# A change to a kernel

A Trainium2 kernel in raw Bass. Each change is traced through the code before it is run; then its result is given, and at the end why.

## The inputs

From the reference program:

~~~python
D_MODEL = 1024
BATCH = 1
SEQ = 128
DEPTH = 2
DEC_BATCH = 1
DEC_SEQ = 512
PAST_LEN = 128
GRID_W = 64
N_MIXERS = 2
N_ATTN_LAYERS = (DEPTH + N_MIXERS - 1) // N_MIXERS
N_SSD_LAYERS = DEPTH // N_MIXERS
N_HEADS = 16
N_KV_HEADS = 4
HEAD_DIM = D_MODEL // N_HEADS
KV_REP = N_HEADS // N_KV_HEADS
ROPE_THETA = 10000.0
Q_BLOCK = 128
SSD_EXPAND = 2
D_INNER = SSD_EXPAND * D_MODEL
SSD_HEAD_DIM = 64
SSD_HEADS = D_INNER // SSD_HEAD_DIM
SSD_GROUPS = 4
SSD_REP = SSD_HEADS // SSD_GROUPS
D_STATE = 128
D_CONV = 5
CHUNK = 128
CONV_DIM = D_INNER + 2 * SSD_GROUPS * D_STATE
IN_PROJ_DIM = D_INNER + CONV_DIM + 2 * SSD_HEADS
N_EXPERTS = 16
N_EXPERT_GROUPS = 4
EXPERTS_PER_GROUP = N_EXPERTS // N_EXPERT_GROUPS
TOP_K = 2
D_FF_EXPERT = D_MODEL // 4
EPS = 1e-6
kernel_name = "hybrid_gqa_ssd_moe_diffusion_step"
F32 = jnp.float32
~~~

The reference program's inputs, by name, type and shape:

~~~text
x_prompt: float32 [1, 128, 1024]
x_sample: float32 [1, 512, 1024]
c: float32 [1, 1024]
c_ctx: float32 [1024]
cache_k: float32 [1, 1, 128, 4, 64]
cache_v: float32 [1, 1, 128, 4, 64]
state_ssm: float32 [1, 1, 2, 32, 64, 128]
mod_w: float32 [2, 1024, 6144]
mod_b: float32 [2, 6144]
norm1_g: float32 [2, 1024]
norm2_g: float32 [2, 1024]
attn_w_qkv: float32 [1, 1024, 1536]
attn_q_norm_g: float32 [1, 64]
attn_k_norm_g: float32 [1, 64]
attn_w_o: float32 [1, 1024, 1024]
ssd_in_proj: float32 [1, 1024, 5184]
ssd_conv_w: float32 [1, 5, 3072]
ssd_conv_b: float32 [1, 3072]
ssd_dt_bias: float32 [1, 2, 32]
ssd_a_log: float32 [1, 2, 32]
ssd_d: float32 [1, 32]
ssd_norm_g: float32 [1, 2048]
ssd_out_proj: float32 [1, 2048, 1024]
router_w: float32 [1024, 16]
router_b: float32 [16]
expert_w_gate: float32 [2, 16, 1024, 256]
expert_w_up: float32 [2, 16, 1024, 256]
expert_w_down: float32 [2, 16, 256, 1024]
~~~

## The kernel

This version passes the check below. Parts that the changes do not touch are left out, as marked.

~~~python
import math
import numpy as np
import concourse.bass as bass
from concourse import mybir
from contextlib import ExitStack
F32 = mybir.dt.float32
I32 = mybir.dt.int32
U32 = mybir.dt.uint32
ALU = mybir.AluOpType
ACT = mybir.ActivationFunctionType
AX = mybir.AxisListType
P = 128
D = 1024
KD = D // P
SEQ, DEC = 128, 512
TOK = SEQ + DEC
NT = TOK // P
PAST = 128
GRID_W = 64
NH, NKV, HD = 16, 4, 64
QK = (NH + NKV) * HD
DI = 2048
SH, SG, SP, SN = 32, 4, 64, 128
# ... lines 24 to 29 left out
PG = 1024
T_ID, T_UP, T_LOW, T_GT, T_LT, T_ONE = (i * P for i in range(6))
T_COS = 6 * P
T_SIN = T_COS + (NT - 1) * HD
# ... lines 34 to 36 left out
T_END = T_SUM + 2
# ... lines 38 to 40 left out
    for at, m in ((T_ID, r == c), (T_UP, r <= c), (T_LOW, r >= c), (T_GT, r > c), (T_LT, r < c), (T_ONE, r >= 0)):
# ... lines 42 to 58 left out
        self.eng, self.sem, self.n = eng, sem, 0
# ... lines 60 to 63 left out
def backbone(nc, x_prompt, x_sample, c, c_ctx, cache_k, cache_v, state_ssm, mod_w, mod_b, norm1_g, norm2_g,
# ... lines 65 to 67 left out
    mod_d = nc.dram_tensor("mod_rows", (2, 2, 2, 3, D), F32, kind="Internal").ap()
    ctx = ExitStack()
    with ctx:
        def sb(name, shape, dt=F32):
            return ctx.enter_context(nc.sbuf_tensor(name, shape, dt))
        def sem(name):
            return ctx.enter_context(nc.semaphore(name))
# ... lines 75 to 77 left out
        tab = sb("tab", [P, T_END])
        ps = ctx.enter_context(nc.psum_tensor("ps", [P, 8, 512], F32))
        psf = ps[:, :, :].rearrange("p b n -> p (b n)")
        def page(at, n, parts=P):
            a = int(at * PG)
            return mem[0:parts, a:a + n]
        ident = tab[:, T_ID:T_ID + P]
        X = page(0, NT * D).rearrange("p (t n) -> p t n", t=NT)
        HT = page(5, KD * TOK).rearrange("p (k n) -> p k n", k=KD)
        WS = [page(10 + 4 * i, 4 * PG).rearrange("p (k n) -> p k n", k=KD) for i in range(3)]
        MB_ROWS = 3 * KD
# ... lines 89 to 97 left out
        small = sb("small", [P, NT * 2 * SH])
# ... lines 99 to 102 left out
        JUNK, G = page(39, D), page(40, D)
        ssq = sb("ssq", [P, 8])
        V = page(34, 6 * 256).rearrange("p (t n) -> p t n", t=6)
# ... lines 106 to 108 left out
        QF = page(39.25, D)
        KDUP = page(40.25, 512).rearrange("p (g two d) -> p g two d", g=NKV, two=2)
        KDC = page(49, 512).rearrange("p (g two d) -> p g two d", g=NKV, two=2)
        KOUT = page(49.5, 256)
        QT = page(41, 8 * TOK).rearrange("p (m n) -> p m n", m=8)
# ... lines 114 to 126 stand in the diff
        zeros = page(49.75, 256)
        route = page(41, 2048)
        def cut(at, *shape):
            v = route[:, at:at + math.prod(shape)]
            return v if len(shape) == 1 else v.rearrange("p (a b) -> p a b", a=shape[0]) if len(shape) == 2 \
# ... lines 132 to 155 left out
        XT = page(44, NT * 512).rearrange("p (t n) -> p t n", t=NT)
        BT, CT = page(46.5, TOK), page(47.125, TOK)
        BK = page(47.75, NT * P).rearrange("p (t n) -> p t n", t=NT)
# ... lines 159 to 173 left out
        CW = page(17.5, 144).rearrange("p (c j) -> p c j", j=6)
# ... lines 175 to 180 left out
        DTB, AROW = page(32, 64), page(32, 128)[:, 64:128]
# ... lines 182 to 190 left out
        s_init, s_x = sem("s_init"), sem("s_x")
        s_condT, s_condS, s_condZ = sem("s_condT"), sem("s_condS"), sem("s_condZ")
        s_w = sems("s_w", 3)
        s_wused = sems("s_wused", 3)
        s_mc, s_mt, s_mrow = sem("s_mc"), sem("s_mt"), sem("s_mrow")
        s_ms, s_mturn, s_mcols = sem("s_ms"), sem("s_mturn"), sem("s_mcols")
        s_apd, s_apa = sem("s_apd"), sem("s_apa")
        s_modst = sems("s_modst", 2)
        s_mb = sems("s_mb", 4)
        o_dve, o_act, o_pool = sem("o_dve"), sem("o_act"), sem("o_pool")
        s_amod = sem("s_amod")
        s_ss, s_var, s_sd = sem("s_ss"), sem("s_var"), sem("s_sd")
        s_hm, s_h, s_ht, s_hT = sem("s_hm"), sem("s_h"), sem("s_ht"), sem("s_hT")
# ... lines 204 to 213 stand in the diff
        (s_wx, s_wbc, s_raw, s_ip, s_u, s_c0, s_cv, s_sl, s_tx, s_txe, s_rt, s_rte, s_xsd, s_st, s_ste, s_fs, s_cb,
         s_cbm, s_E, s_M, s_xs, s_yd, s_yo, s_y, s_D, s_pad) = (sem(n) for n in (
            "s_wx s_wbc s_raw s_ip s_u s_c0 s_cv s_sl s_tx s_txe s_rt s_rte s_xsd s_st s_ste s_fs s_cb "
            "s_cbm s_E s_M s_xs s_yd s_yo s_y s_D s_pad").split())
        s_fso = sems("s_fso", 2)
        s_sub = sems("s_sub", 2)
        s_cst = sem("s_cst")
        s_cq = sems("s_cq", 2)
        s_z, s_zs, s_yz, s_yq, s_ryv, s_ryd, s_yt, s_yte = (
            sem(n) for n in "s_z s_zs s_yz s_yq s_ryv s_ryd s_yt s_yte".split())
        s_op2, s_om, s_xadd, s_out = sem("s_op2"), sem("s_om"), sem("s_xadd"), sem("s_out")
# ... lines 225 to 227 left out
        def moe_sems():
            names = "logit score sel pos slot sc xt xtc gu silu act at atc dn ycopy np all".split()
            m = {n: sem(f"s_e_{n}") for n in names}
            for n in "lgu ldn lxg yst gat".split():
                m[n] = sems(f"s_e_{n}", 2)
            m["x2"], m["wa"], m["wg"] = sem("s_x2"), sem("s_wa"), sem("s_wg")
# ... lines 234 to 242 left out
        def _(sp):
            sp.dma_start(tab[:, :], consts).then_inc(s_init, 16)
# ... lines 245 to 248 left out
            sp.dma_start(X[:, 0, :], x_prompt[0]).then_inc(s_x, 16)
            sp.dma_start(X[:, 1:NT, :], x_sample[0].rearrange("(t p) n -> p t n", p=P)).then_inc(s_x, 16)
            wv = [mod_w[l].rearrange("(k p) (b n) -> b p k n", p=P, n=512) for l in range(2)]
            with sp.Fori(0, 2) as i:
                for j in range(3):
                    sp.wait_ge(s_wused[j], i + 1)
                    sp.dma_start(WS[j], wv[0][i * 3 + j]).then_inc(s_w[j], 16)
            for j in range(3):
                sp.wait_ge(s_wused[j], 3)
                sp.dma_start(WS[j], w_qkv[0].rearrange("(k p) (j n) -> j p k n", p=P, j=3)[j]).then_inc(s_w[j], 16)
# ... lines 259 to 273 stand in the diff
            sp.dma_start(RW[:, :, :], router_w.rearrange("(k p) e -> p k e", p=P)).then_inc(s_rw, 16)
            sp.dma_start(RB[:, :], router_b.partition_broadcast(P)).then_inc(s_rw, 16)
            def expert_loads(l):
                sp.wait_ge(ES["np"], l + 1)
                done = 0 if l == 0 else sp.value_load(npi[0:1, 0:1], min_val=1, max_val=MAXT // 2)
                pairs = sp.value_load(npi[0:1, l:l + 1], min_val=1, max_val=MAXT // 2)
                if l == 0:
                    sp.wait_ge(s_op, NT)
# ... lines 282 to 284 left out
                with sp.Fori(0, pairs) as i:
                    turn = i + done
                    e = [sp.value_load(eoti[0:1, bass.ds(i * 2 + j, 1)], min_val=0, max_val=NE - 1) for j in range(2)]
                    for j in range(2):
                        sp.wait_ge(ES["gu"], turn * 2 + j + 1)
                        sp.dma_start(WS[j][:, :, 0:FF], gv[e[j]]).then_inc(ES["lgu"][j], 16)
                        sp.dma_start(WS[j][:, :, FF:2 * FF], uv[e[j]]).then_inc(ES["lgu"][j], 16)
                        if j == 0:
                            sp.wait_ge(ES["sc"], 2 * NT * 16 * (l + 1))
                            for m in range(2):
                                sp.wait_ge(ES["xt"], turn * 2 + m + 1)
# ... lines 296 to 351 left out
        def _(pe):
# ... lines 353 to 366 left out
            def mod_chunk(j, n):
                pe.wait_ge(s_mcols, n + 1)
                for k in range(KD):
                    q = 32 * (k % 4)
                    last = nc.tensor.matmul(ps[q:q + 32, 7, :], CONDP[:, k, :], WS[j][:, k, :], start=(k < 4), stop=(k >= 4))
                last.then_inc(s_wused[j], 1)
            def mod_turn():
                for m in range(4):
                    last = nc.tensor.matmul(ps[:, 7, 2 * m:2 * m + 2], MS[:, m * P:(m + 1) * P], tab[:, T_SUM:T_END],
                                            start=True, stop=True)
                last.then_inc(s_mturn, 1)
            def mod_rows(q0, q1, n):
                pe.wait_ge(s_mc, n)
                for cc in range(2):
                    last = nc.tensor.transpose(ps[0:(q1 - q0) * MB_ROWS, 6, cc * P:(cc + 1) * P],
                                               MODC[:, cc, q0 * MB_ROWS:q1 * MB_ROWS], ident)
                last.then_inc(s_mt, 1)
# ... lines 384 to 394 left out
            def turn_heads(t):
                src = [QF[:, 0:512], QF[:, 512:1024], KDUP[:, :, :, :].rearrange("p g two d -> p (g two d)")]
                if t == NT:
                    pe.wait_ge(s_kv, 48)
                    src = [KDC[:, :, :, :].rearrange("p g two d -> p (g two d)")]
                else:
                    pe.wait_ge(s_qf, t + 1)
                for r, s in enumerate(src):
                    m = 3 * t + r
                    if m >= 2:
                        pe.wait_ge(s_tqe, m - 1)
                    for a in range(4):
                        last = nc.tensor.transpose(ps[:, 6 + m % 2, a * P:(a + 1) * P], s[:, a * P:(a + 1) * P], ident)
                    last.then_inc(s_tq, 1)
            for j in range(3):
                pe.wait_ge(s_w[j], 3 * 16)
# ... lines 411 to 413 left out
            pe.wait_ge(s_mrow, 1)
            for t in range(NT):
# ... lines 416 to 418 left out
                for j in range(3):
                    for k in range(KD):
                        last = nc.tensor.matmul(ps[:, 3 * (t % 2) + j, :], HT[:, k, t * P:(t + 1) * P], WS[j][:, k, :],
                                                start=(k == 0), stop=(k == KD - 1))
                last.then_inc(s_qkv, 1)
                if t >= 1:
# ... lines 425 to 481 stand in the diff
            for n, j in enumerate((0, 2)):
                pe.wait_ge(s_w[j], 64)
# ... lines 484 to 518 stand in the diff
                pe.wait_ge(s_rw, 32)
                for t in range(NT):
                    pe.wait_ge(s_hT, nn * NT + t + 1)
                    for k in range(KD):
                        last = nc.tensor.matmul(ps[:, 4, t * NE:(t + 1) * NE], HT[:, k, t * P:(t + 1) * P], RW[:, k, :],
# ... lines 524 to 526 left out
                ones = tab[:, T_ONE:T_ONE + P]
                before = tab[:, T_LT:T_LT + P]
# ... lines 529 to 539 left out
                with pe.Fori(0, pairs) as i:
                    turn = i + done
# ... lines 542 to 603 left out
            with pe.Fori(0, SG) as g:
                pe.wait_ge(s_zs, g * 5 + 1)
                for st in range(8):
# ... lines 607 to 621 left out
                    if st == 2 or st >= 4:
# ... lines 623 to 630 left out
                        src = CVT[a % 2] if a > 0 else BT
# ... lines 632 to 692 left out
            for t in range(NT):
                for b in range(2):
# ... lines 695 to 697 left out
                        pe.wait_ge(s_yte, n - 1)
                    for k in range(KD):
                        last = nc.tensor.transpose(psf[:, b * 1024 + k * P:b * 1024 + (k + 1) * P],
                                                   Y[:, t, (b * KD + k) * P:(b * KD + k + 1) * P], ident)
                    last.then_inc(s_yt, 1)
# ... lines 703 to 712 stand in the diff
                    if n >= 4:
                        pe.wait_ge(s_om, n - 3)
                    if n == 0:
                        pe.wait_ge(s_y, SG * 5 + 1)
# ... lines 717 to 724 left out
        def _(act):
# ... lines 726 to 729 left out
            def norm_squares(nn):
# ... lines 731 to 734 left out
                nc.scalar.activation(ssq[:, 5:6], ssq[:, 0:1], ACT.Copy).then_inc(s_ss, 1)
                act.wait_ge(s_var, nn + 1)
                nc.scalar.activation(ssq[:, 0:NT], ssq[:, 0:NT], ACT.Sqrt).then_inc(s_sd, 1)
            def norm_columns(nn):
                for t in range(NT):
                    n = nn * NT + t
                    act.wait_ge(s_ht, n + 1)
                    nc.scalar.activation(HT[:, :, t * P:(t + 1) * P],
                                         psf[:, (n % 2) * 1024:(n % 2) * 1024 + 1024].rearrange("p (k n) -> p k n", k=KD),
                                         ACT.Copy).then_inc(s_hT, 1)
# ... lines 745 to 751 left out
            def mod_rows_out(q0, q1, n):
                act.wait_ge(s_mt, n)
                rows = (q1 - q0) * MB_ROWS
                nc.scalar.activation(MROW[0:rows], ps[0:rows, 6, 0:2 * P].rearrange("b (c n) -> b c n", c=2), ACT.Copy)\
                    .then_inc(s_mrow, 1)
# ... lines 757 to 759 left out
            nc.scalar.activation(COLS0, ps[:, 7, 0:P], ACT.Copy).then_inc(s_condS, 1)
            norm_squares(0)
            norm_columns(0)
            act.wait_ge(s_hT, NT)
# ... lines 764 to 771 stand in the diff
                    nc.scalar.activation(d, ps[:, 6 + m % 2, :].rearrange("p (a n) -> p a n", a=4), ACT.Copy)\
                        .then_inc(s_tqe, 1)
            for t in range(NT):
                b = 3 * (t % 2) * 512
                act.wait_ge(s_qkv, t + 1)
                nc.scalar.activation(SQ, psf[:, b:b + QK], ACT.Square).then_inc(s_sq, 1)
                nc.scalar.activation(V[:, t, :], psf[:, b + QK:b + QK + 256], ACT.Copy).then_inc(s_v, 1)
                act.wait_ge(s_varq, t + 1)
                nc.scalar.activation(rs[:, :], rs[:, :], ACT.Sqrt).then_inc(s_sdq, 1)
# ... lines 781 to 805 stand in the diff
                    act.wait_ge(s_x1, l * NT + t + 1)
                    order(nc.scalar.activation(SQX, X[:, t, :], ACT.Square, accum_out=ssq[:, t:t + 1]))
                nc.scalar.activation(ssq[:, 5:6], ssq[:, 0:1], ACT.Copy).then_inc(s_ss, 1)
                act.wait_ge(s_var, nn + 1)
# ... lines 810 to 817 left out
                with act.Fori(0, pairs) as i:
                    turn = i + done
                    for j in range(2):
                        act.wait_ge(ES["xt"], turn * 2 + j + 3)
                        nc.scalar.activation(XGT[j], psf[:, j * 1024:(j + 1) * 1024].rearrange("p (k n) -> p k n", k=KD),
                                             ACT.Copy).then_inc(ES["xtc"], 1)
                    for j in range(2):
                        act.wait_ge(ES["gu"], turn * 2 + j + 3)
                        nc.scalar.activation(SG_[j], ps[:, 4 + j, 0:FF], ACT.Silu).then_inc(ES["silu"], 1)
                    for j in range(2):
                        act.wait_ge(ES["at"], turn * 2 + j + 2)
                        nc.scalar.activation(AT[j], psf[:, j * 1024:j * 1024 + FF], ACT.Copy).then_inc(ES["atc"], 1)
# ... lines 830 to 870 left out
            with act.Fori(0, SG) as g:
                act.wait_ge(s_D, g * 5 + 1)
                for st in range(9):
                    if st < 6:
# ... lines 875 to 882 left out
                        nc.scalar.activation(AC2[st % 2], U[st % 2][:, 2:2 + AW], ACT.Identity,
                                             scale=CW[:, bass.ds(ch, 1), 2:3].rearrange("p a b -> p (a b)"),
                                             bias=CW[:, bass.ds(ch, 1), 5:6].rearrange("p a b -> p (a b)")).then_inc(s_c0, 1)
                    if 1 <= st <= 6:
# ... lines 887 to 890 left out
                        dst = (BT, CT)[a] if a < 2 else CVT[a % 2]
                        nc.scalar.activation(dst[:, SEQ:TOK], AC2[a % 2][:, 0:DEC], ACT.Silu)
                        nc.scalar.activation(dst[:, 0:SEQ], AC2[a % 2][:, DEC + 2:DEC + 2 + SEQ], ACT.Silu).then_inc(s_sl, 1)
                    if st == 3 or 5 <= st:
                        a = st - 3
                        act.wait_ge(s_tx, g * 5 + max(a - 1, 0) + 1)
                        dst = XT[:, :, (a - 2) * P:(a - 1) * P] if a > 0 else BK
# ... lines 898 to 909 left out
                def square(t):
                    act.wait_ge(s_yz, g * 5 + t + 2)
                    act.wait_ge(s_yq, g * 5 + t + 1)
                    nc.scalar.activation(ZS[t % 2], Y[:, t, bass.ds(g * 512, 512)], ACT.Square,
                                         accum_out=ssy[:, t, bass.ds(g, 1)]).then_inc(s_yq, 1)
# ... lines 915 to 929 left out
        def _(dve):
# ... lines 931 to 933 left out
            def norm_rows(nn):
                half = nn % 2
# ... lines 936 to 954 left out
            def mod_product(j, n, used):
                dve.wait_ge(s_wused[j], used)
                nc.vector.tensor_copy(MS, ps[:, 7, :]).then_inc(s_ms, 1)
            def mod_columns(n):
                dve.wait_ge(s_mturn, n + 1)
                nc.vector.tensor_tensor(MODC[:, :, bass.ds(n * 4, 4)], ps[:, 7, 0:8].rearrange("p (b c) -> p c b", c=2),
                                        bias_cols[:, bass.ds(n * 4, 4)].unsqueeze(1).to_broadcast([P, 2, 4]), ALU.add)\
                    .then_inc(s_mcols, 1)
            def factors(l):
                first = 2 * l * MB_ROWS
# ... lines 965 to 988 left out
            for t in range(NT):
# ... lines 990 to 992 left out
                nc.vector.tensor_scalar(rs[:, :], rs[:, :], 1.0 / HD, EPS, ALU.mult, ALU.add).then_inc(s_varq, 1)
# ... lines 994 to 996 left out
                if t == 1:
                    dve.wait_ge(s_qf, 1)
                nc.vector.tensor_tensor(QN.rearrange("p (h d) -> p h d", d=HD),
                                        psf[:, b:b + QK].rearrange("p (h d) -> p h d", d=HD),
                                        rs[:, :].unsqueeze(2).to_broadcast([P, NH + NKV, HD]), ALU.mult).then_inc(s_qn, 1)
                dve.wait_ge(s_qg, t + 1)
                if t >= 1:
                    dve.wait_ge(s_t2, t)
                    cos = tab[:, T_COS + (t - 1) * HD:T_COS + t * HD].unsqueeze(1).to_broadcast([P, NH + NKV, HD])
                    order(nc.vector.tensor_tensor(QN.rearrange("p (h d) -> p h d", d=HD),
                                                  QN.rearrange("p (h d) -> p h d", d=HD), cos, ALU.mult))
                    dve.wait_ge(s_tq, 3 * t)
                    nc.vector.tensor_tensor(QF, QN[:, 0:D], T2[:, 0:D], ALU.add)
                    nc.vector.tensor_tensor(KDUP,
                                            QN[:, D:QK].rearrange("p (g d) -> p g d", d=HD).unsqueeze(2).to_broadcast([P, NKV, 2, HD]),
                                            T2[:, D:QK].rearrange("p (g d) -> p g d", d=HD).unsqueeze(2).to_broadcast([P, NKV, 2, HD]),
                                            ALU.add).then_inc(s_qf, 1)
                else:
                    nc.vector.tensor_copy(QF, QN[:, 0:D])
# ... lines 1016 to 1060 stand in the diff
                dve.wait_ge(s_op, t + 1)
                b = 2048 + 1024 * (t % 2)
                if t >= 1:
                    dve.wait_ge(s_x1, t)
                nc.vector.tensor_tensor(JUNK, psf[:, b:b + D], MB[0][:, 2, min(t, 1), :], ALU.mult).then_inc(s_opm, 1)
            def moe(l):
# ... lines 1067 to 1071 left out
                order(V_.tensor_tensor(biased, score, RB[:, :].unsqueeze(1).to_broadcast([P, NT, NE]), ALU.add))
# ... lines 1073 to 1135 left out
                with dve.Fori(0, pairs) as i:
                    turn = i + done
# ... lines 1138 to 1153 left out
            bias = DTB.rearrange("p (d h) -> p d h", d=2).unsqueeze(1).to_broadcast([P, NT, 2, SH])
# ... lines 1155 to 1178 left out
            with dve.Fori(0, SG) as g:
# ... lines 1180 to 1191 left out
                for i, (d, cc) in enumerate(UNITS[:6]):
                    src, dst = (cc - 1, cc) if d == 0 else (cc - 1, cc - 2)
# ... lines 1194 to 1273 left out
        def _(pool):
# ... lines 1275 to 1298 left out
            pool.dma_start(V[:, NT, :], cache_v[0, 0].rearrange("p g d -> p (g d)")).then_inc(s_kv, 16)
# ... lines 1300 to 1303 left out
            for t in range(NT):
# ... lines 1305 to 1308 left out
                nc.gpsimd.tensor_tensor(QN[:, D:QK].rearrange("p (h d) -> p h d", d=HD),
                                        QN[:, D:QK].rearrange("p (h d) -> p h d", d=HD),
                                        gqk[:, 1, :].unsqueeze(1).to_broadcast([P, NKV, HD]), ALU.mult).then_inc(s_qg, 1)
                if t >= 1:
                    pool.wait_ge(s_qg, t + 1)
                    sin = tab[:, T_SIN + (t - 1) * HD:T_SIN + t * HD].rearrange("p (a d) -> p a d", a=2)
                    qv = QN.rearrange("p (h a d) -> p a h d", a=2, d=HD // 2)
                    tv = T2.rearrange("p (h a d) -> p a h d", a=2, d=HD // 2)
                    if t >= 2:
                        pool.wait_ge(s_qf, t)
                    for a in range(2):
                        last = nc.gpsimd.tensor_tensor(tv[:, a], qv[:, 1 - a],
                                                       sin[:, a, :].unsqueeze(1).to_broadcast([P, NH + NKV, HD // 2]), ALU.mult)
                    last.then_inc(s_t2, 1)
# ... lines 1323 to 1340 stand in the diff
                pool.wait_ge(s_opm, t + 1)
                nc.gpsimd.tensor_tensor(X[:, t, :], X[:, t, :], JUNK, ALU.add).then_inc(s_x1, 1)
            def moe(l):
                nn = 2 * l + 1
# ... lines 1345 to 1348 left out
                for t in range(NT):
                    pool.wait_ge(s_h, nn * NT + t + 1)
                    for a in range(2):
                        pool.indirect_dma_start(xs_d, bass.IndirectOffsetOnAxis(ap=sloti[:, a, t:t + 1], axis=0),
# ... lines 1353 to 1437 left out
~~~

## The check

Each version is built for the chip and then run in the instruction-level simulator with its race detector on. The run must end, and the outputs must be finite and agree with the reference within bounds. A version can fail by a data race, a semaphore race, a deadlock, NaN or inf, wrong values, a read of memory that it has not written, or a refusal by the build. The simulator fills memory that was never written with NaN and refuses most reads of bytes that still belong to an earlier tile.

## Change 1, to the kernel above

~~~diff
--- before.py
+++ after.py
@@ -114,13 +114,39 @@
         KT = page(46, 4 * 768).rearrange("p (g n) -> p g n", g=4)
         gqk = small[:, P:2 * P].rearrange("p (a d) -> p a d", a=2)
         rs = sb("rs", [P, NH + NKV])
-        PR = [page(35.5 + 0.625 * i, 640) for i in range(2)]
-        PT = [page(36.75 + 0.625 * i, 640) for i in range(2)]
-        QC = page(39.25, D).rearrange("p (m n) -> p m n", m=8)
-        OA = page(28, NT * D).rearrange("p (t n) -> p t n", t=NT)
-        nmx = small[:, 2 * P:2 * P + NH]
-        den = small[:, 2 * P + NH:2 * P + 2 * NH]
-        rden = small[:, 2 * P + 2 * NH:2 * P + 3 * NH]
+        PR = [page(22.75 + 0.5 * i, 512) for i in range(4)]
+        PRC = [page(24.75 + 0.5 * i, 512).rearrange("p (r n) -> p r n", r=4) for i in range(2)]
+        RS = KT[:, :, TOK:]
+        SC = [tab[:, a:a + 2 * P].rearrange("p (a n) -> p a n", a=2) for a in (T_COS, T_SIN)]
+        KBD = [page(at, 2 * P) for at in (25.75, 33.75, 35.5, 35.75)]
+        PT = [page(at, 10 * 512).rearrange("p (a j n) -> p a j n", a=2, j=5) for at in (28, 36)]
+        RX = page(49, 512).rearrange("p (r a d) -> p r a d", r=4, a=2)
+        nmx, den, rden = (small[:, 2 * P + NH * i:2 * P + NH * (i + 1)] for i in range(3))
+        nmm, nmc, denc = (small[:, 64 + NH * i:64 + NH * (i + 1)] for i in range(3))
+        PAIRS = NT * NH // 2
+        CTX_PAIRS = NH // 2
+        HALVES = 2 * NT
+        DRAIN = PAIRS + 5
+        def parts(s):
+            pair = s - 1
+            if pair < 0 or pair >= PAIRS:
+                return []
+            cached = ["c"] if pair % 2 == 1 else []
+            return cached if pair < CTX_PAIRS else ["e"] + cached + ["o"]
+        unit, by_dve, by_act = {}, {}, {}
+        for s in range(DRAIN):
+            for u in parts(s):
+                unit[s - 1, u] = len(unit)
+                by = by_act if u == "o" else by_dve
+                by[s - 1, u] = len(by)
+        def copied(n):
+            return (sum(1 for k in by_dve if unit[k] <= n), sum(1 for k in by_act if unit[k] <= n))
+        def blocks(q, k):
+            if q < 0 or q >= HALVES:
+                return []
+            return ([4] if k == 3 else []) if q < 2 else ([0, 1], [2], [3], [4])[k]
+        def mod_number(s):
+            return 8 + (s - CTX_PAIRS - 1) // 2 if s % 2 == 1 and CTX_PAIRS < s < PAIRS else None
         RW = sb("RW", [P, KD, NE])
         RB = sb("RB", [P, NE])
         mark, mk2 = sb("mark", [P, 1]), sb("mk2", [P, 1])
@@ -204,10 +230,9 @@
         s_gqk, s_kv = sem("s_gqk"), sem("s_kv")
         s_qkv, s_sq, s_v, s_varq, s_sdq, s_qn, s_qg, s_t2, s_qf, s_tq, s_tqe = (
             sem(n) for n in "s_qkv s_sq s_v s_varq s_sdq s_qn s_qg s_t2 s_qf s_tq s_tqe".split())
-        s_S, s_max, s_exp, s_T, s_pte, s_pv, s_oev, s_qc = (
-            sem(n) for n in "s_S s_max s_exp s_T s_pte s_pv s_oev s_qc".split())
-        s_ot, s_otT, s_op, s_opm, s_x1 = (sem(n) for n in "s_ot s_otT s_op s_opm s_x1".split())
-        o_rden = sem("o_rden")
+        s_S, s_Sc, s_max, s_exp, s_T, s_ptd, s_pta, s_pv, s_oev, s_rx, s_rs, s_kz, s_Scc = (
+            sem(n) for n in "s_S s_Sc s_max s_exp s_T s_ptd s_pta s_pv s_oev s_rx s_rs s_kz s_Scc".split())
+        s_op, s_opm, s_x1 = (sem(n) for n in "s_op s_opm s_x1".split())
         o_u, o_cv, o_pv, o_y = sem("o_u"), sem("o_cv"), sem("o_pv"), sem("o_y")
         s_rw, s_zero, s_clear = sem("s_rw"), sem("s_zero"), sem("s_clear")
         s_ssdin, s_pre_pe, s_pre_act, s_pre_dve = (sem(n) for n in "s_ssdin s_pre_pe s_pre_act s_pre_dve".split())
@@ -259,15 +284,19 @@
             sp.dma_start(gqk[:, 0, :], q_g.partition_broadcast(P)).then_inc(s_gqk, 16)
             sp.dma_start(gqk[:, 1, :], k_g.partition_broadcast(P)).then_inc(s_gqk, 16)
             sp.wait_ge(s_qkv, NT)
-            wov = w_o[0].rearrange("(k p) (j n) -> j p k n", p=P, j=2)
-            sp.dma_start(WS[1], wov[1]).then_inc(s_w[1], 16)
+            wov = w_o[0].rearrange("(b a r d) (j n) -> j a b d r n", b=2, a=2, r=4, j=2)
+            def load_wo(j):
+                for a in range(2):
+                    for b in range(2):
+                        sp.dma_start(WS[j][64 * a:64 * a + 64, 4 * b:4 * b + 4, :], wov[j, a, b]).then_inc(s_w[j], 16)
+            load_wo(1)
             for r0, rounds, l, b0 in ((0, 3, 0, 6), (3, 6, 1, 0)):
                 with sp.Fori(0, rounds) as i:
                     for m, j in enumerate((0, 2)):
                         sp.wait_ge(s_wused[j], i + (r0 + 3))
                         sp.dma_start(WS[j], wv[l][i * 2 + (b0 + m)]).then_inc(s_w[j], 16)
             sp.wait_ge(s_wused[0], 12)
-            sp.dma_start(WS[0], wov[0]).then_inc(s_w[0], 16)
+            load_wo(0)
             sp.wait_ge(s_zero, 1)
             sp.dma_start(xs_d.rearrange("(p a) (b n) -> p (a b) n", p=P, n=256),
                          zeros.unsqueeze(1).to_broadcast([P, MAXT * 4, 256])).then_inc(s_clear, 16)
@@ -425,57 +454,58 @@
                     turn_heads(t - 1)
             turn_heads(NT - 1)
             turn_heads(NT)
-            def attend(T, k0, nk, chunks=()):
-                def scores(h):
-                    u = T * NH + h
-                    b, half = h % 2, h % 2
-                    if h == 0:
-                        pe.wait_ge(s_qc, T + 1)
-                    if not (isinstance(T, int) and T == 0 and h < 2):
-                        pe.wait_ge(s_exp, u - 1)
-                    q = QC[64 * half:64 * half + 64, h // 2, :]
-                    kk = KT[64 * half:64 * half + 64, h // 4, :]
-                    n = min(nk, 4) * P
-                    last = nc.tensor.matmul(ps[:, 2 * b, 0:n], q, kk[:, k0 * P:k0 * P + n], start=True, stop=True)
-                    if nk > 4:
-                        last = nc.tensor.matmul(ps[:, 2 * b + 1, 0:P], q, kk[:, k0 * P + n:k0 * P + n + P],
-                                                start=True, stop=True)
-                    last.then_inc(s_S, 1)
-                def turn(h):
-                    u = T * NH + h
-                    pe.wait_ge(s_exp, u + 1)
-                    if not (isinstance(T, int) and T == 0 and h == 0):
-                        pe.wait_ge(s_pte, u)
-                    for j in range(nk):
-                        last = nc.tensor.transpose(psf[:, 2048 + j * P:2048 + (j + 1) * P],
-                                                   PR[h % 2][:, j * P:(j + 1) * P], ident)
-                    last.then_inc(s_T, 1)
-                def values(h):
-                    u = T * NH + h
-                    if h % 8 == 0 and not (isinstance(T, int) and T == 0 and h == 0):
-                        pe.wait_ge(s_oev, 2 * T + h // 8)
-                    pe.wait_ge(s_pte, u + 1)
-                    for j in range(nk):
-                        last = nc.tensor.matmul(ps[:, 6, (h % 8) * HD:(h % 8 + 1) * HD],
-                                                PT[h % 2][:, j * P:(j + 1) * P],
-                                                V[:, k0 + j, (h // 4) * HD:(h // 4 + 1) * HD],
-                                                start=(j == 0), stop=(j == nk - 1))
-                    last.then_inc(s_pv, 1)
-                for s in range(NH + 2):
-                    if chunks and s % 4 == 3:
-                        pe.wait_ge(s_ms, i * 4 + (9 + s // 4))
-                    if s < NH:
-                        scores(s)
-                    if 1 <= s <= NH:
-                        turn(s - 1)
-                    if s >= 2:
-                        values(s - 2)
-                    if chunks and s % 4 == 1 and s < NH:
-                        m, j = s // 4, (0, 2)[s // 4 % 2]
-                        pe.wait_ge(s_w[j], (i * 2 + (5 + m // 2)) * 16)
-                        mod_chunk(j, i * 4 + (8 + m))
-                    if chunks and s % 4 == 3:
-                        mod_turn()
+            def scores(s):
+                T, p = divmod(s, NH // 2)
+                b = 2 * (s % 2)
+                if s >= 2:
+                    pe.wait_ge(s_exp, 2 * s - 2)
+                k0, n = (0, P) if T == 0 else (P, 4 * P)
+                for a in range(2):
+                    half = slice(64 * a, 64 * a + 64)
+                    last = nc.tensor.matmul(ps[:, b + a, 0:n], QT[half, p, T * P:(T + 1) * P], KT[half, p // 2, k0:k0 + n],
+                                            start=True, stop=True)
+                last.then_inc(s_S, 1)
+                if T > 0:
+                    if s > CTX_PAIRS:
+                        pe.wait_ge(s_Scc, s - CTX_PAIRS)
+                    nc.tensor.matmul(ps[:, 4, 0:2 * P], QT[:, p, T * P:(T + 1) * P], KBD[p // 2],
+                                     start=True, stop=True).then_inc(s_Sc, 1)
+            def turn(pair, u):
+                n = unit[pair, u]
+                if n >= 1:
+                    on_dve, on_act = copied(n - 1)
+                    if on_dve:
+                        pe.wait_ge(s_ptd, on_dve)
+                    if on_act:
+                        pe.wait_ge(s_pta, on_act)
+                pe.wait_ge(s_exp, 2 * pair + (1 if u == "e" else 2))
+                for j in range(4):
+                    src = PRC[pair // 2 % 2][:, j, :] if u == "c" else PR[(2 * pair + (u == "o")) % 4][:, j * P:(j + 1) * P]
+                    last = nc.tensor.transpose(ps[:, 5, j * P:(j + 1) * P], src, ident)
+                last.then_inc(s_T, 1)
+            def values(q, j):
+                T, G = divmod(q, 2)
+                if j in (0, 4):
+                    on_dve, on_act = copied(unit[4 * q + 3, "c" if q < 2 else "o"])
+                    pe.wait_ge(s_ptd, on_dve)
+                    if on_act:
+                        pe.wait_ge(s_pta, on_act)
+                    if q >= 1:
+                        pe.wait_ge(s_oev, q)
+                first, final = (q < 2 or j == 0), j == 4
+                tile = 0 if T == 0 else (NT if j == 4 else j + 1)
+                for a in range(2):
+                    g = 2 * G + a
+                    nc.tensor.matmul(ps[64 * a:64 * a + 64, 6, :], V[:, tile, g * HD:(g + 1) * HD], PT[q % 2][:, a, j, :],
+                                     start=first, stop=final)
+            def shares(q, after):
+                pe.wait_ge(s_rx, q + 1)
+                if after is not None:
+                    pe.wait_ge(s_mcols, after + 2)
+                for r in range(4):
+                    last = nc.tensor.matmul(ps[:, 7, r * P:(r + 1) * P], RX[:, r].rearrange("p a d -> p (a d)"), ident,
+                                            start=True, stop=True)
+                last.then_inc(s_pv, 1)
             pe.wait_ge(s_qn, NT)
             pe.wait_ge(s_v, NT)
             pe.wait_ge(s_tqe, 16)
@@ -484,35 +514,49 @@
                 mod_chunk(j, 6 + n)
                 pe.wait_ge(s_ms, 7 + n)
                 mod_turn()
-            attend(0, 0, 1)
-            with pe.Fori(0, NT - 1) as i:
-                attend(i + 1, 1, 5, True)
-            pe.wait_ge(s_oev, 10)
-            mod_rows(1, 4, 2)
-            for s in range(NT + 1):
-                if s < NT:
-                    t = s
-                    if t >= 2:
-                        pe.wait_ge(s_otT, t - 1)
+            for s in range(DRAIN):
+                q, k = divmod(s - 1, 4)
+                q = q - 1
+                units, pieces = parts(s), blocks(q, k)
+                if s < PAIRS:
+                    scores(s)
+                if "e" in units:
+                    turn(s - 1, "e")
+                for j in pieces:
+                    values(q, j)
+                if mod_number(s - 1) is not None:
+                    pe.wait_ge(s_ms, mod_number(s - 1) + 1)
+                    mod_turn()
+                if mod_number(s) is not None:
+                    n = mod_number(s)
+                    j = (0, 2)[n % 2]
+                    pe.wait_ge(s_w[j], (1 + n // 2) * 16)
+                    if q >= 1:
+                        pe.wait_ge(s_oev, q)
+                    mod_chunk(j, n)
+                if "c" in units:
+                    turn(s - 1, "c")
+                if k == 3 and q >= 0:
+                    shares(q, mod_number(s - 1))
+                if "o" in units:
+                    turn(s - 1, "o")
+            pe.wait_ge(s_w[0], 16 * 16)
+            pe.wait_ge(s_w[1], 16 * 7)
+            pe.wait_ge(s_ptd, len(by_dve))
+            pe.wait_ge(s_pta, len(by_act))
+            for t in range(NT):
+                pe.wait_ge(s_oev, 2 * t + 2)
+                if t == 1:
+                    pe.wait_ge(s_oev, HALVES)
+                    mod_rows(1, 4, 2)
+                    pe.wait_ge(s_mrow, 2)
+                if t >= 2:
+                    pe.wait_ge(s_opm, t - 1)
+                for j in range(2):
                     for k in range(KD):
-                        last = nc.tensor.transpose(psf[:, (t % 2) * 1024 + k * P:(t % 2) * 1024 + (k + 1) * P],
-                                                   OA[:, t, k * P:(k + 1) * P], ident)
-                    last.then_inc(s_ot, 1)
-                if s >= 1:
-                    t = s - 1
-                    pe.wait_ge(s_otT, t + 1)
-                    if t == 0:
-                        pe.wait_ge(s_w[0], 16 * 13)
-                        pe.wait_ge(s_w[1], 16 * 4)
-                    if t == 1:
-                        pe.wait_ge(s_mrow, 2)
-                    if t >= 2:
-                        pe.wait_ge(s_opm, t - 1)
-                    for j in range(2):
-                        for k in range(KD):
-                            last = nc.tensor.matmul(ps[:, 4 + 2 * (t % 2) + j, :], HT[:, k, t * P:(t + 1) * P],
-                                                    WS[j][:, k, :], start=(k == 0), stop=(k == KD - 1))
-                    last.then_inc(s_op, 1)
+                        last = nc.tensor.matmul(ps[:, 4 + 2 * (t % 2) + j, :], HT[:, k, t * P:(t + 1) * P], WS[j][:, k, :],
+                                                start=(k == 0), stop=(k == KD - 1))
+                last.then_inc(s_op, 1)
             def moe(l):
                 nn = 2 * l + 1
                 norm_transposes(nn)
@@ -703,10 +747,10 @@
             for a in range(2):
                 if a == 0:
                     pe.wait_ge(s_wbc, 32 * SG + 16)
-                    pe.wait_ge(s_w[0], 16 * 14)
+                    pe.wait_ge(s_w[0], 16 * 17)
                 else:
                     pe.wait_ge(s_w[2], 16 * 13)
-                    pe.wait_ge(s_w[1], 16 * 5)
+                    pe.wait_ge(s_w[1], 16 * 8)
                 for t in range(NT):
                     n = a * NT + t
                     pe.wait_ge(s_yte, 2 * t + 2)
@@ -764,8 +808,7 @@
             modulate(0)
             mod_rows_out(0, 1, 1)
             def head_columns(t):
-                dst = [QT[:, 0:4, t * P:(t + 1) * P], QT[:, 4:8, t * P:(t + 1) * P], KT[:, :, t * P:(t + 1) * P]] \
-                    if t < NT else [KT[:, :, t * P:(t + 1) * P]]
+                dst = [QT[:, 0:4, t * P:(t + 1) * P], QT[:, 4:8, t * P:(t + 1) * P], KT[:, :, t * P:(t + 1) * P]]
                 for r, d in enumerate(dst):
                     m = 3 * t + r
                     act.wait_ge(s_tq, m + 1)
@@ -781,25 +824,56 @@
                 if t >= 1:
                     head_columns(t - 1)
             head_columns(NT - 1)
-            head_columns(NT)
-            def probabilities(T, nk):
-                for h in range(NH):
-                    u = T * NH + h
-                    act.wait_ge(s_max, u + 1)
-                    if not (isinstance(T, int) and T == 0 and h < 2):
-                        act.wait_ge(s_T, u - 1)
-                    nc.scalar.activation(PR[h % 2][:, 0:nk * P], psf[:, 1024 * (h % 2):1024 * (h % 2) + nk * P],
+            act.wait_ge(s_tq, 16)
+            act.wait_ge(s_kz, 1)
+            for g in range(NKV):
+                for a in range(2):
+                    half = slice(64 * a, 64 * a + 64)
+                    last = nc.scalar.activation(KBD[g][half, a * P:(a + 1) * P], ps[half, 7, g * P:(g + 1) * P], ACT.Copy)
+            last.then_inc(s_tqe, 1)
+            def exponentials(s, a):
+                T, p = divmod(s, NH // 2)
+                h = 2 * p + a
+                if a == 0:
+                    act.wait_ge(s_max, s + 1)
+                bank = 2 * (s % 2) + a
+                if T == 0:
+                    if s >= 4:
+                        act.wait_ge(s_T, unit[2 * (s // 2) - 3, "c"] + 1)
+                    nc.scalar.activation(PRC[s // 2 % 2][:, h % 4, :], ps[:, bank, 0:P],
                                          ACT.Exp, bias=nmx[:, h:h + 1], accum_out=den[:, h:h + 1]).then_inc(s_exp, 1)
-            probabilities(0, 1)
-            with act.Fori(0, NT - 1) as i:
-                probabilities(i + 1, 5)
+                    return
+                if s >= CTX_PAIRS + 2:
+                    act.wait_ge(s_T, unit[s - 2, "eo"[a]] + 1)
+                nc.scalar.activation(PR[(2 * s + a) % 4], ps[:, bank, :],
+                                     ACT.Exp, bias=nmx[:, h:h + 1], accum_out=den[:, h:h + 1])
+                if a == 0:
+                    act.wait_ge(s_T, unit[2 * (s // 2) - 3, "c"] + 1)
+                nc.scalar.activation(PRC[s // 2 % 2][:, h % 4, :], SC[s % 2][:, a, :],
+                                     ACT.Exp, bias=nmx[:, h:h + 1], accum_out=denc[:, h:h + 1]).then_inc(s_exp, 1)
+            def turned_out(pair):
+                q = pair // 4
+                act.wait_ge(s_T, unit[pair, "o"] + 1)
+                if q >= 2:
+                    act.wait_ge(s_pv, q - 1)
+                nc.scalar.activation(PT[q % 2][:, pair // 2 % 2, 0:4, (2 * pair + 1) % 4 * P:((2 * pair + 1) % 4 + 1) * P],
+                                     ps[:, 5, :].rearrange("p (j n) -> p j n", j=4), ACT.Copy).then_inc(s_pta, 1)
+            def shares_out(q):
+                act.wait_ge(s_pv, q + 1)
+                if q >= 1:
+                    act.wait_ge(s_oev, q)
+                nc.scalar.activation(RS, ps[:, 7, :].rearrange("p (r n) -> p r n", r=4), ACT.Copy).then_inc(s_rs, 1)
+            for s in range(DRAIN):
+                q, k = divmod(s - 1, 4)
+                if s < PAIRS:
+                    exponentials(s, 0)
+                    exponentials(s, 1)
+                if k == 3 and q >= 1:
+                    shares_out(q - 1)
+                if "o" in parts(s):
+                    turned_out(s - 1)
             act.wait_ge(s_modst[0], 16)
             mod_rows_out(1, 4, 2)
-            for t in range(NT):
-                act.wait_ge(s_ot, t + 1)
-                nc.scalar.activation(HT[:, :, t * P:(t + 1) * P],
-                                     psf[:, (t % 2) * 1024:(t % 2) * 1024 + 1024].rearrange("p (k n) -> p k n", k=KD),
-                                     ACT.Copy).then_inc(s_otT, 1)
             def moe(l):
                 nn = 2 * l + 1
                 for t in range(NT):
@@ -1016,45 +1090,67 @@
                     nc.vector.tensor_copy(KOUT, QN[:, D:QK])
                     nc.vector.tensor_copy(KDUP, QN[:, D:QK].rearrange("p (g d) -> p g d", d=HD)
                                           .unsqueeze(2).to_broadcast([P, NKV, 2, HD])).then_inc(s_qf, 1)
-            def softmax_parts(T, nk, chunks=False):
-                def row_max(h):
-                    dve.wait_ge(s_S, T * NH + h + 1)
-                    nc.vector.tensor_reduce(nmx[:, h:h + 1], psf[:, 1024 * (h % 2):1024 * (h % 2) + nk * P],
-                                            AX.X, ALU.max, negate=True).then_inc(s_max, 1)
-                def turned(h):
-                    u = T * NH + h
-                    dve.wait_ge(s_T, u + 1)
-                    if not (isinstance(T, int) and T == 0 and h < 2):
-                        dve.wait_ge(s_pv, u - 1)
-                    nc.vector.tensor_copy(PT[h % 2][:, 0:nk * P], psf[:, 2048:2048 + nk * P]).then_inc(s_pte, 1)
-                def normed(half):
-                    dve.wait_ge(s_pv, T * NH + 8 * half + 8)
-                    hs = slice(8 * half, 8 * half + 8)
-                    nc.vector.reciprocal(rden[:, hs], den[:, hs]).then_inc(o_rden, 1)
-                    dve.wait_ge(o_rden, 2 * T + half + 1)
-                    nc.vector.tensor_tensor(
-                        OA[:, T, 512 * half:512 * half + 512].rearrange("p (h d) -> p h d", d=HD),
-                        ps[:, 6, :].rearrange("p (h d) -> p h d", d=HD),
-                        rden[:, hs].unsqueeze(2).to_broadcast([P, 8, HD]), ALU.mult).then_inc(s_oev, 1)
-                for s in range(NH + 1):
-                    if s < NH:
-                        row_max(s)
-                    if s >= 1:
-                        turned(s - 1)
-                    if s == 9:
-                        normed(0)
-                    if chunks and s % 4 == 2:
-                        m, j = s // 4, (0, 2)[s // 4 % 2]
-                        mod_product(j, i * 4 + (8 + m), i * 2 + (5 + m // 2))
-                    if chunks and s % 4 == 0 and s > 0:
-                        mod_columns(i * 4 + (7 + s // 4))
-                normed(1)
+            def row_max(s):
+                T, p = divmod(s, NH // 2)
+                b, hs = 2 * (s % 2), slice(2 * p, 2 * p + 2)
+                dve.wait_ge(s_S, s + 1)
+                if T == 0:
+                    nc.vector.tensor_reduce(nmx[:, hs], ps[:, b:b + 2, 0:P], AX.X, ALU.max, negate=True).then_inc(s_max, 1)
+                    return
+                nc.vector.tensor_reduce(nmm[:, hs], ps[:, b:b + 2, :], AX.X, ALU.max, negate=True)
+                dve.wait_ge(s_Sc, s - CTX_PAIRS + 1)
+                nc.vector.tensor_copy(SC[s % 2], ps[:, 4, 0:2 * P].rearrange("p (a n) -> p a n", a=2)).then_inc(s_Scc, 1)
+                dve.wait_ge(s_Scc, s - CTX_PAIRS + 1)
+                order(nc.vector.tensor_reduce(nmc[:, hs], SC[s % 2], AX.X, ALU.max, negate=True))
+                nc.vector.tensor_tensor(nmx[:, hs], nmm[:, hs], nmc[:, hs], ALU.min).then_inc(s_max, 1)
+            def turned(pair, u):
+                q = pair // 4
+                dve.wait_ge(s_T, unit[pair, u] + 1)
+                if q >= 2:
+                    dve.wait_ge(s_pv, q - 1)
+                if u == "c":
+                    nc.vector.tensor_copy(PT[q % 2][:, pair // 2 % 2, 4, :], ps[:, 5, :]).then_inc(s_ptd, 1)
+                else:
+                    r = 2 * pair % 4
+                    nc.vector.tensor_copy(PT[q % 2][:, pair // 2 % 2, 0:4, r * P:(r + 1) * P],
+                                          ps[:, 5, :].rearrange("p (j n) -> p j n", j=4)).then_inc(s_ptd, 1)
+            def share_rows(q):
+                T, G = divmod(q, 2)
+                hs = slice(8 * G, 8 * G + 8)
+                dve.wait_ge(s_exp, 8 * q + 8)
+                if T > 0:
+                    order(nc.vector.tensor_tensor(den[:, hs], den[:, hs], denc[:, hs], ALU.add))
+                order(nc.vector.reciprocal(rden[:, hs], den[:, hs]))
+                if q >= 1:
+                    dve.wait_ge(s_pv, q)
+                nc.vector.tensor_copy(RX, rden[:, hs].rearrange("p (a r) -> p r a", a=2).unsqueeze(3)
+                                      .to_broadcast([P, 4, 2, HD])).then_inc(s_rx, 1)
+            def normed(q):
+                T, G = divmod(q, 2)
+                dve.wait_ge(s_rs, q + 1)
+                nc.vector.tensor_tensor(HT[:, 4 * G:4 * G + 4, T * P:(T + 1) * P],
+                                        ps[:, 6, :].rearrange("p (r n) -> p r n", r=4), RS, ALU.mult).then_inc(s_oev, 1)
             for n, j in enumerate((0, 2)):
                 mod_product(j, 6 + n, 4)
                 mod_columns(6 + n)
-            softmax_parts(0, 1)
-            with dve.Fori(0, NT - 1) as i:
-                softmax_parts(i + 1, 5, True)
+            for s in range(DRAIN):
+                q, k = divmod(s - 1, 4)
+                q = q - 1
+                if s < PAIRS:
+                    row_max(s)
+                if "e" in parts(s):
+                    turned(s - 1, "e")
+                if mod_number(s - 1) is not None:
+                    mod_columns(mod_number(s - 1))
+                if "c" in parts(s):
+                    turned(s - 1, "c")
+                if k == 2 and 0 <= q < HALVES:
+                    share_rows(q)
+                if k == 3 and q >= 0:
+                    normed(q)
+                if mod_number(s) is not None:
+                    n = mod_number(s)
+                    mod_product((0, 2)[n % 2], n, 1 + n // 2)
             factors(1)
             dve.wait_ge(s_mb[0], 16)
             for t in range(NT):
@@ -1323,18 +1419,14 @@
             pool.wait_ge(s_qf, 1)
             pool.dma_start(new_k[0, 0].rearrange("p g d -> p (g d)"), KOUT).then_inc(s_out, 16)
             pool.dma_start(new_v[0, 0].rearrange("p g d -> p (g d)"), V[:, 0, :]).then_inc(s_out, 16)
-            def query_columns(T):
-                nc.gpsimd.tensor_copy(QC, QT[:, :, bass.ds(T * P, P)] if not isinstance(T, int)
-                                      else QT[:, :, T * P:(T + 1) * P]).then_inc(s_qc, 1)
-            pool.wait_ge(s_tqe, 16)
-            query_columns(0)
-            with pool.Fori(0, NT - 1) as i:
-                pool.wait_ge(s_S, (i + 1) * NH)
-                query_columns(i + 1)
+            pool.wait_ge(s_qf, NT)
+            for g in range(NKV):
+                last = nc.gpsimd.memset(KBD[g], 0.0)
+            last.then_inc(s_kz, 1)
             store_modulation(1, 4, 2)
             for t in range(NT):
                 if t == 3:
-                    pool.wait_ge(s_ot, NT)
+                    pool.wait_ge(s_oev, HALVES)
                     pool.wait_ge(s_modst[1], 16)
                     spread_modulation(0, 1)
                     pool.dma_start(G, norm2_g[0].partition_broadcast(P)).then_inc(s_mb[1], 16)
~~~

### Trace

1. Diff in order.
 - Layout: PR, PRC, KBD, PT, RX in `mem`; RS in the last 128 columns of KT; SC over the cos/sin parts of `tab`; six statistics in `small`; helpers `parts`, `unit`, `copied`, `blocks`, `mod_number`.
 - Semaphores: seven names in, five out.
 - SP: `load_wo` uses four DMAs per half.
 - PE: scores (banks 0-4), turns (5), values (6), shares and mod chunks (7), then output projection from HT.
 - Thresholds 14→17 and 5→8.
 - ACT: KBD copy, exponentials, turned_out, shares_out.
 - DVE: row_max, turned, share_rows, normed.
 - Pool: memset of KBD, query_columns removed, `s_oev` replaces `s_ot`.

2. Layout in pages. WS ends at 22. PR is 22.75-24.75, PRC 24.75-25.75, KBD 25.75-26, 33.75-34, 35.5-36, PT 28-33 and 36-41, V 34-35.5, QT 41-46, KT 46-49, RX 49-49.5, KOUT from 49.5. No two of these overlap. PT[1] covers QF, KDUP, JUNK and G. QF and KDUP are last read by PE transposes, before any turn on the same queue, and the copies into PT wait for `s_T` of those turns. RX covers KDC, read before `s_tq` 16. MB, MS, CONDP and COLS0 stand in left-out lines, as does whatever holds `small[:, 64:112]`; those overlaps cannot be decided here.

3. SC: T_COS=768 and T_SIN=1024, 256 columns each, ending at 1280. The last cos read is DVE's own and goes through `order`. The sin reads end before `s_t2`, which DVE waits for. Closed.

4. KBD. Is it written before it is read, and zero off the diagonal? Pool waits `s_qf` 5, clears four blocks, increments `s_kz`. ACT waits `s_tq` 16 and `s_kz`, then copies bank 7 (m=15, 6+15%2=7) into the diagonal blocks. `s_tqe` gets 15 from head_columns and one here, so PE's wait for 16 holds and also frees bank 7. QT over 128 rows times KBD gives columns 0-127 for head 2p and 128-255 for 2p+1. Cached keys no longer need KT's last block, so RS is free there.

5. Weights. The row index splits as b·512+a·256+r·64+d, so head = 4(2b+a)+r. WS rows 64a+d, slice 4b+r. Normed writes HT slice 4G+r from bank 6 partitions 64a+d, where values used group 2G+a. The orders agree. Counts: s_w[1] 3+4=7, s_w[0] 12+4=16, later 8 and 17. Each wait is for the complete total, the safe form according to the Trainium skill's page "DMA: Bandwidth & Descriptors".

6. Unit numbers. Pairs 0-7 give c on odd pairs (4). Pairs 8-39 give e and o each, and c on 16 of them. by_dve=52, by_act=32. PE's issue order in a step is e, c, o, which matches `unit`. Each turn waits until all earlier units were copied, so bank 5 has one user at a time.

7. Scores and softmax. scores(s) waits `s_exp` 2s-2, which is both exponentials of pair s-2; those followed `s_max`, so DVE's reads of the two banks are done too. At s=0 and 1, `s_qn` 5 and `s_v` 5 free the old QKV banks. Bank 4 at s=9 waits `s_Scc` 1, the copy for s=8. SC[s%2] is rewritten after `s_S` s+1, which follows the exponentials of s-2. On DVE, nmm is followed by the copy whose `s_Scc` DVE itself awaits; nmc goes through `order`; the minimum of negated maxima is the right sign.

8. PR and PRC reuse. At s=10, a=0, ACT waits for unit (8,e) and for a=1 unit (8,o): the same slots mod 4. PRC slot s//2%2 at s=4 waits for (1,c), at s=8 for (5,c), at s=39 for (35,c). Turn c waits `s_exp` 2·pair+2, all four heads written. Does ACT block PE? (s-2,o) is issued in PE step s-1, ahead of what it needs in step s. No cycle.

9. PT. turned for q≥2 waits `s_pv` q-1, set by shares(q-2) after its values. For pair 8, q=2: shares(0) at step 8, turned at step 9. values(q,0) or (q,4) waits for copies through pair 4q+3. For q<2 only slot 4 is written and read, with V tile 0; at T>0 slot 4 uses tile 5 and slots 0-3 tiles 1-4. Every slot read has been written.

10. Bank 6. Two groups, a=0 and a=1, are interleaved with `start` on j=0. The Trainium skill's page "PSUM — Partial Sum Buffer" bounds the clear to the quadrants written, and partitions 0-63 and 64-127 are different quadrants. The next q waits `s_oev` q. Sums survive.

11. Bank 7 shared by chunks and shares: can they meet?
 - Step 9: `mod_chunk` 8 waits `s_oev` 1, set by normed(0) after ACT's read.
 - Step 10: mod_turn, mod_columns.
 - Step 12: shares(1) follows turn of chunk 9 and waits `s_mcols` 11; mod_columns(9) raises it to 11.
 - Step 8: shares(0) waits `s_rx` 1, later on DVE than mod_columns(7).
 - Step 40: after=23, wait 25.
 - Step 44: shares(9) waits `s_rx` 10, behind normed(8), which waited `s_rs` 9.
Closed for every use. Chunk 8 uses s_w[0] at 80 and wused 5, chunk 23 s_w[2] at 192 and wused 12, the old sequence.

12. Cycle search in step 12. PE: scores(12), e, values(1,4)... here q=(11//4)-1=1,k=3, so one piece; mod_turn(9), c, shares(1), o. DVE: row_max, e, mod_columns(9), c, normed(1). ACT: exponentials(12), shares_out(1), turned_out(11). Every wait points to an earlier item in these lists. share_rows(1) ran in step 11 and needed `s_exp` 16, from step 7. In step 13 values are for q=2, after turned_out(11). Last step 44: q=9, k=3 on all three engines, and ACT's q-1=9. The drain matches.

13. Statistics. den of heads in G is rewritten at s=4q, after `s_max` 4q+1; share_rows(q-2) runs on DVE in step 4q-1, before row_max(4q). The add, reciprocal and RX copy are separated by `order`. RX waits `s_pv` q; RS waits `s_oev` q. RXᵀ·identity yields 1/den for head 4(2G+a)+r at row 64a+d. normed has one PSUM input.

14. Output projection. `s_ptd` 52 follows row_max(39), freeing bank 4; `s_pta` 32 follows the last exponentials, freeing banks 0-3 for later transposes. t=1 waits `s_oev` 10, then mod_rows in bank 6 and `s_mrow` 2 before writing banks 6 and 7. Pool's G and spread wait `s_oev` 10, after every PT and KBD read. JUNK follows `s_op`. Semaphores grow by two.

15. Weighing: no fault follows from the printed lines. The riskiest new access is shares writing bank 7 among mod chunks, closed by `s_mcols` after+2 and `s_oev` q. What remains open is unseen residents of `small[:, 64:112]` and pages 22.75-26 and 33.75. The forecast is that the version passes.

Verdict before the run: it passes the check (chance of passing: 76 in 100).

### Result

The version passed the check. It also gave the right result on a Trainium2 chip.

## Why change 1 passed

A near version failed with a data race:

~~~text
PsumBankConflict: PSUM bank conflict (core 0): PE WRITE(ps) and the earlier DVE READ(ps) both use PSUM bank 4, partitions 0-31, and nothing orders them: the earlier instruction is DVE instruction #90 and engine PE is only synchronized with DVE instructions through #88.
Prior Instruction I-4802 : DVE TensorReduce wait:S[s_Sc]>=1 out=[dt.float32@small_set+80:[[320, 128], [1, 2]]] in=[dt.float32@ps_set+2048:[[4096, 128], [128, 2], [1, 128]]] op=AluOpType.max axis=AxisListType.X negate=True  update:S[o_dve]++1
[cut]
~~~

From that version to this one:

~~~diff
--- before.py
+++ after.py
@@ -118,4 +118,5 @@
         PRC = [page(24.75 + 0.5 * i, 512).rearrange("p (r n) -> p r n", r=4) for i in range(2)]
         RS = KT[:, :, TOK:]
+        SC = [tab[:, a:a + 2 * P].rearrange("p (a n) -> p a n", a=2) for a in (T_COS, T_SIN)]
         KBD = [page(at, 2 * P) for at in (25.75, 33.75, 35.5, 35.75)]
         PT = [page(at, 10 * 512).rearrange("p (a j n) -> p a j n", a=2, j=5) for at in (28, 36)]
@@ -230,6 +231,6 @@
         s_qkv, s_sq, s_v, s_varq, s_sdq, s_qn, s_qg, s_t2, s_qf, s_tq, s_tqe = (
             sem(n) for n in "s_qkv s_sq s_v s_varq s_sdq s_qn s_qg s_t2 s_qf s_tq s_tqe".split())
-        s_S, s_Sc, s_max, s_exp, s_T, s_ptd, s_pta, s_pv, s_oev, s_rx, s_rs, s_kz = (
-            sem(n) for n in "s_S s_Sc s_max s_exp s_T s_ptd s_pta s_pv s_oev s_rx s_rs s_kz".split())
+        s_S, s_Sc, s_max, s_exp, s_T, s_ptd, s_pta, s_pv, s_oev, s_rx, s_rs, s_kz, s_Scc = (
+            sem(n) for n in "s_S s_Sc s_max s_exp s_T s_ptd s_pta s_pv s_oev s_rx s_rs s_kz s_Scc".split())
         s_op, s_opm, s_x1 = (sem(n) for n in "s_op s_opm s_x1".split())
         o_u, o_cv, o_pv, o_y = sem("o_u"), sem("o_cv"), sem("o_pv"), sem("o_y")
@@ -466,5 +467,7 @@
                 last.then_inc(s_S, 1)
                 if T > 0:
-                    nc.tensor.matmul(ps[:, 4, 128 * b:128 * b + 256], QT[:, p, T * P:(T + 1) * P], KBD[p // 2],
+                    if s > CTX_PAIRS:
+                        pe.wait_ge(s_Scc, s - CTX_PAIRS)
+                    nc.tensor.matmul(ps[:, 4, 0:2 * P], QT[:, p, T * P:(T + 1) * P], KBD[p // 2],
                                      start=True, stop=True).then_inc(s_Sc, 1)
             def turn(pair, u):
@@ -847,5 +850,5 @@
                 if a == 0:
                     act.wait_ge(s_T, unit[2 * (s // 2) - 3, "c"] + 1)
-                nc.scalar.activation(PRC[s // 2 % 2][:, h % 4, :], ps[:, 4, 256 * (s % 2) + a * P:256 * (s % 2) + (a + 1) * P],
+                nc.scalar.activation(PRC[s // 2 % 2][:, h % 4, :], SC[s % 2][:, a, :],
                                      ACT.Exp, bias=nmx[:, h:h + 1], accum_out=denc[:, h:h + 1]).then_inc(s_exp, 1)
             def turned_out(pair):
@@ -1097,6 +1100,7 @@
                 nc.vector.tensor_reduce(nmm[:, hs], ps[:, b:b + 2, :], AX.X, ALU.max, negate=True)
                 dve.wait_ge(s_Sc, s - CTX_PAIRS + 1)
-                order(nc.vector.tensor_reduce(nmc[:, hs], ps[:, 4, 128 * b:128 * b + 256].rearrange("p (a n) -> p a n", a=2),
-                                              AX.X, ALU.max, negate=True))
+                nc.vector.tensor_copy(SC[s % 2], ps[:, 4, 0:2 * P].rearrange("p (a n) -> p a n", a=2)).then_inc(s_Scc, 1)
+                dve.wait_ge(s_Scc, s - CTX_PAIRS + 1)
+                order(nc.vector.tensor_reduce(nmc[:, hs], SC[s % 2], AX.X, ALU.max, negate=True))
                 nc.vector.tensor_tensor(nmx[:, hs], nmm[:, hs], nmc[:, hs], ALU.min).then_inc(s_max, 1)
             def turned(pair, u):
~~~

Bank 4 holds the cached-key scores of every pair from 8 on, so it is where this version could most easily have broken. DVE copies them out with `nc.vector.tensor_copy(SC[s % 2], ps[:, 4, 0:2 * P]...)` and increments `s_Scc`. PE's next write waits with `pe.wait_ge(s_Scc, s - CTX_PAIRS)`, so at s=9 it needs 1, the copy of s=8. Both the maximum and ACT's exponential read `SC`, which leaves that copy as bank 4's only score reader. `SC[s % 2]` is itself safe: `scores(s)` waits `s_exp` 2s-2, both exponentials of s-2.

The near version wrote `ps[:, 4, 128 * b:128 * b + 256]`, alternating halves of one bank with no wait on the readers of the other half. The message names DVE's TensorReduce with `s_Sc>=1`, output `small_set+80` and input `ps_set+2048`. That is `nmc` of s=8 reading columns 0-255 of bank 4. The PE writer's line is cut; it is likely the cached-key matmul of s=9, in columns 256-511. ACT's direct read had the same exposure.

The deciding rule, in the message and on the Trainium skill's page "PSUM — Partial Sum Buffer", is that two engines conflict by bank and quadrant, even in disjoint columns.

The trace in hindsight. The forecast was right. Step 7 decided the place the near version shows: "Bank 4 at s=9 waits `s_Scc` 1, the copy for s=8". Step 15 instead ranked bank 7 as riskiest; step 11 closes that one too. Recounted, 52 and 32 copies, `s_w` totals 7 and 16, `s_mcols` 11 and 25, and last step 44 all hold. No step's conclusion is false, but step 12 words one count wrongly: at step 44 ACT's own `q` is 10, since its code does not subtract 1, and only its `q - 1` is 9. Step 2 left open `small[:, 64:112]` and pages 22.75-26 and 33.75, whose other users are in left-out lines; the pass settles that doubt for the checker, and the right result on the chip supports it. Step 11 also rests on an initial `s_mcols` increment that is not printed.

To carry over. When a change makes TensorE write alternating halves of one PSUM bank while VectorE or ScalarE reads the other half, check that each write waits for the last reader of the whole bank; disjoint columns give no protection.
